# A change to a kernel

A Trainium2 kernel in raw Bass for eight cores. Each change is traced through the code before it is run; then its result is given, and at the end why.

## The inputs

From the reference program:

~~~python
D_MODEL = 1024
BATCH = 8
SEQ = 2048
DEPTH = 1
HEAD_DIM = 64
NSA_HEADS = 8
NSA_KV_GROUPS = 2
NSA_HPG = NSA_HEADS // NSA_KV_GROUPS
FOX_HEADS = 8
NSA_WIDTH = NSA_HEADS * HEAD_DIM
FOX_WIDTH = FOX_HEADS * HEAD_DIM
NSA_KV_WIDTH = NSA_KV_GROUPS * HEAD_DIM
CMP_BLOCK = 32
CMP_STRIDE = 16
CMP_HIDDEN = 128
SEL_BLOCK = 64
N_SELECT = 16
WINDOW = 512
Q_BLOCK = 128
SEL_Q_BLOCK = 32
D_FF = 4 * D_MODEL
NORM_EPS = 1e-6
NEG_INF = -1e30
FORCE_SCORE = 1e9
IN_SIZES = (NSA_WIDTH,) + (NSA_KV_WIDTH,) * 6 + (3 * NSA_HEADS, FOX_WIDTH, FOX_WIDTH, FOX_WIDTH, FOX_HEADS)
IN_WIDTH = sum(IN_SIZES)
IN_OFFSETS = tuple(int(o) for o in np.cumsum(IN_SIZES)[:-1])
kernel_name = "hybrid_nsa_fox_gated_block"
def setup_inputs(seed: int = 0) -> dict:
    key = jax.random.key(seed)
    ks = jax.random.split(key, 20)
    L = DEPTH
    nrm = lambda k, shape, fan: jax.random.normal(k, shape, jnp.float32) * fan ** -0.5
    gain = lambda k, shape: 1.0 + 0.01 * jax.random.normal(k, shape, jnp.float32)
    return {
        "x": jax.random.normal(ks[0], (BATCH, SEQ, D_MODEL), jnp.float32),
        "norm_mix": gain(ks[1], (L, D_MODEL)),
        "w_in": nrm(ks[2], (L, D_MODEL, IN_WIDTH), D_MODEL),
        "cmp_pos_k": 0.1 * jax.random.normal(ks[3], (L, CMP_BLOCK, HEAD_DIM), jnp.float32),
        "cmp_w1_k": nrm(ks[4], (L, CMP_BLOCK * HEAD_DIM, CMP_HIDDEN), CMP_BLOCK * HEAD_DIM),
        "cmp_w2_k": nrm(ks[5], (L, CMP_HIDDEN, HEAD_DIM), CMP_HIDDEN),
        "cmp_pos_v": 0.1 * jax.random.normal(ks[6], (L, CMP_BLOCK, HEAD_DIM), jnp.float32),
        "cmp_w1_v": nrm(ks[7], (L, CMP_BLOCK * HEAD_DIM, CMP_HIDDEN), CMP_BLOCK * HEAD_DIM),
        "cmp_w2_v": nrm(ks[8], (L, CMP_HIDDEN, HEAD_DIM), CMP_HIDDEN),
        "fox_f_bias": jax.random.uniform(ks[9], (L, FOX_HEADS), jnp.float32, 1.0, 6.0),
        "w_branch_nsa": nrm(ks[10], (L, NSA_WIDTH, D_MODEL), NSA_WIDTH),
        "w_branch_fox": nrm(ks[11], (L, FOX_WIDTH, D_MODEL), FOX_WIDTH),
        "w_merge_gate": nrm(ks[12], (L, D_MODEL, 2 * D_MODEL), D_MODEL),
        "b_merge_gate": 0.01 * jax.random.normal(ks[13], (L, 2 * D_MODEL), jnp.float32),
        "w_out": nrm(ks[14], (L, D_MODEL, D_MODEL), D_MODEL),
        "norm_mlp": gain(ks[15], (L, D_MODEL)),
        "w_up": nrm(ks[16], (L, D_MODEL, D_FF), D_MODEL),
        "w_down": nrm(ks[17], (L, D_FF, D_MODEL), D_FF),
        "norm_final": gain(ks[18], (D_MODEL,)),
    }
~~~

## The kernel

This version passes the check below. Parts that the changes do not touch are left out, as marked.

~~~python
import numpy as np
from contextlib import ExitStack
import concourse.bass as bass
import concourse.mybir as mybir
from concourse.bass_utils import run_bass_kernel_spmd
F32 = mybir.dt.float32
BF16 = mybir.dt.bfloat16
AF = mybir.ActivationFunctionType
ALU = mybir.AluOpType
NEG = -30000.0
T = 2048
D = 1024
NSLOT = 4
BLK = {}
_names = (['W1K', 'W1V', 'KV', 'TM', 'QN'] + ['FOX%d' % p for p in range(4)] + ['MG%d' % j for j in range(4)]
          + ['BR0', 'BR1', 'OUT0', 'OUT1'] + ['UP%d' % f for f in range(8)] + ['DOWN%d' % f for f in range(8)])
for _i, _n in enumerate(_names):
    BLK[_n] = _i
NBLK = len(_names)
PIECES = {'TM': [(0, 2304)], 'KV': [(1024 * j, 1024 * j + 1024) for j in range(4)]}
STREAM = ['TM', 'KV', 'QN', 'W1V', 'FOX0', 'FOX1', 'X2', 'X3', 'FOX2', 'FOX3']
STREAM += ['MG0', 'BR0', 'MG1', 'MG2', 'BR1', 'MG3', 'OUT0', 'OUT1', 'UP0']
# ... lines 23 to 25 left out
def _std_block(W):
    W = np.asarray(W, np.float32)
    if W.shape[1] < 512:
        Wp = np.zeros((W.shape[0], 512), np.float32)
        Wp[:, :W.shape[1]] = W
        W = Wp
    return W.reshape(8, 128, 512).transpose(1, 0, 2).reshape(128, 4096)
def _w1_block(w1):
    a = np.asarray(w1, np.float32).reshape(32, 64, 128).transpose(1, 0, 2)
    return np.concatenate([a, a], 0).reshape(128, 4096)
# ... lines 36 to 66 left out
    gfin = np.ascontiguousarray(np.broadcast_to(np.asarray(inp['norm_final'], np.float32)[None, :], (128, 1024)))
    gmlp = np.ascontiguousarray(np.broadcast_to(np.asarray(inp['norm_mlp'][0], np.float32)[None, :], (128, 1024)))
    prm = np.zeros((128, 249), np.float32)
# ... lines 70 to 80 left out
def host_consts():
    C = {}
# ... lines 83 to 104 left out
    V = (valid & ~forced).astype(np.float32)
# ... lines 106 to 119 left out
    for tg in range(4):
# ... lines 121 to 137 left out
CONST_SHAPES = {'c_tri': [128, 384], 'c_topk': [128, 512], 'c_overlap': [128, 32], 'c_identf': [128, 384],
                'c_qx': [8, 36, T], 'c_kcx': [4, 36, 128], 'c_kx': [2, 36, T], 'c_one': [6, T]}
CONST_SHAPES_F32 = ('c_topk', 'c_identf')
LAG = 4
COOL = 8
DEPTH = 3
NPT = 8
NXS = 6
MM = 0.2157
GE, LT = 128, 0
FRING = [0, 1, 2, 6, 7]
def plan_front():
    order, groups, todo, ring = [], [], [], [0]
    def group(kind, bank=None):
        if bank is None:
            ring[0] += 1
            bank = FRING[ring[0] % 5]
        order.append(('group', len(groups)))
        groups.append({'kind': kind, 'bank': bank})
# ... lines 157 to 191 left out
    for c, tg in ((0, 2), (1, 2), (0, 3)):
# ... lines 193 to 198 left out
    before = {}
# ... lines 200 to 210 left out
def diag_tiles(tg):
    b = 4 * tg
    return [([(b, 0, 512)], [(0, GE, 128)]), ([(b + 1, 128, 384), (b + 3, 384, 128)], [(0, GE, 128), (384, GE, 128)]), ([(b + 2, 256, 256)], [(0, GE, 128)])]
def causal_tiles(tg):
    return [([(i, 0, 512)], []) for i in range(4 * tg)] + diag_tiles(tg)
def window_tiles(tg):
    if tg == 0:
        return diag_tiles(0)
    b = 4 * tg
    tl = [([(b, 0, 512)], [(0, GE, 128)])]
    for j in range(3):
        n = 128 * (j + 1)
        tl.append(([(b - 4 + j, 0, n), (b + j + 1, n, 512 - n)], [(n - 128, LT, 256)]))
    return tl + [([(b - 1, 0, 512)], [(384, LT, 128)])]
class Filler:
    def __init__(self, early, late):
        self.early, self.late = early, late
        self.groups = []
    def cost(self):
        return sum(c for name, costs in self.groups for c in costs)
def plan_attention():
    tiles, units, held, mark = [], [], [0, 0, 0], {}
    def o_bank(first, count, nb=3):
        b = min(range(nb), key=lambda b: held[b])
        assert held[b] <= first
        held[b] = first + count
        return b
# ... lines 238 to 267 left out
    def sel(g, hl, tg, nb=3):
        mark.setdefault(('sel', g, tg), len(tiles))
        cl = causal_tiles(tg)
        tiles.extend(unit(cl, 'sel', 65, o_bank(len(tiles), len(cl), nb), True, g=g, hl=hl, tg=tg))
        mark['selend', g] = len(tiles)
    for tg in range(4):
# ... lines 274 to 305 left out
        for tg in (2, 3):
            sel(1, hl, tg, nb)
    stage = [0] * 4
    cmp_end = mark['cwend', 1]
    last_end = []
    for p in range(4):
        stage.append(len(tiles))
        for a in range(2):
            for tg in range(4):
                cl = causal_tiles(tg)
                tiles.extend(unit(cl, 'fox', 65, o_bank(len(tiles), len(cl), 2), True, p=p, a=a, tg=tg))
                if 2 * p + a == 7:
                    last_end.append(len(tiles))
    stage.append(len(tiles))
    for t, d in enumerate(tiles):
# ... lines 321 to 323 left out
    def filler(early, late):
        fillers.append(Filler(early, late))
        return fillers[-1].groups
    G = filler(0, mark['cw', 1] - 6)
    G.append((('sums', 0), [0.2]))
    for tg in range(4):
        for c in range(2):
            G.append((('qn', c, tg), [MM] * 8))
            if c == 0 and tg < 2:
                G.append((('sums', tg + 1), [0.1]))
    G.append((('free', 'QN'), [0.0]))
    for g in range(2):
# ... lines 336 to 338 left out
        for j, tg in enumerate((2, 3)):
            for s in range(13):
# ... lines 341 to 343 left out
                at_ += 1
            assert at_ + LAG + 3 < mark['sel', g, tg] - 9
            filler(at_ + LAG + 3, mark['sel', g, tg] - 9).append((('rows', g, tg), [0.25]))
    def fox_fill(p, early, late):
        G = filler(early, late)
        G.append((('aug', p), [0.0]))
        for tg in range(4):
            for w in range(2):
                G.append((('fqk', p, tg, w), [MM] * 8))
        for i in range(4):
            G.append((('fv', p, i), [0.057] * 32))
    def ot_fill(c0, nch, early, tgs=(0, 1, 2, 3)):
        G = filler(early, 1 << 30)
        for tg in tgs:
            for c in range(c0, c0 + nch):
                G.append((('ot', c, tg), [0.24]))
    fox_fill(0, mark['cwend', 0], stage[4] - 8)
    fox_fill(1, mark['cwend', 0], stage[5] - 8)
    fox_fill(2, mark['selend', 0] + 4, stage[6] - 8)
    fox_fill(3, stage[4] + 4, stage[7] - 8)
    tiles[stage[6] - 1]['post'] += [('free', 'X2'), ('free', 'X3')]
    ot_fill(0, 4, stage[4] + 6)
    ot_fill(4, 3, stage[7] + 4)
    for tg in range(3):
        ot_fill(7, 1, last_end[tg] + 4, (tg,))
    G = filler(stage[8] - 6, 1 << 30)
    for a in range(2):
        G.append((('mg', a), [MM] * 8))
    steps, state = [], {'open': None, 'credit': 0.0, 'end': -9, 'bank': 0}
    n = len(tiles)
    early_stage = cmp_end + LAG + 2
    groups = []
    def emit_one(t, force=False):
        f = state['open']
        if f is None:
            if not force and t < early_stage and t < state['end'] + COOL:
                return None
            for f_ in fillers:
                if f_.groups and f_.early <= t:
                    f = f_
                    break
            if f is None:
                return None
            state['open'] = f
            kind = f.groups[0][0]
            if kind[0] not in ('free', 'aug') and kind != ('sums', 2):
                if min(t, n - 1) < early_stage:
                    bank = 7
                else:
# ... lines 393 to 404 left out
        if not costs:
            f.groups.pop(0)
            if kind[0] == 'fv' and kind[2] == 3:
                steps.append(('free', 'FOX%d' % kind[1]))
            state['open'] = None
# ... lines 410 to 415 left out
    def finish(t):
        steps.append(('value', t))
        steps.extend(tiles[t]['post'])
# ... lines 419 to 451 left out
class Waits:
    def __init__(self, engine):
        self.engine = engine
        self.had = {}
    def wait_ge(self, sem, value):
        if value > self.had.get(sem.num, 0):
            self.had[sem.num] = value
            self.engine.wait_ge(sem, value)
class Chain:
    def __init__(self, sem, waits):
        self.sem, self.waits, self.n = sem, waits, 0
    def inc(self, instruction):
        self.n += 1
        instruction.then_inc(self.sem, 1)
    def wait_ge(self):
        self.waits.wait_ge(self.sem, self.n)
def build_program():
    nc = bass.Bass('TRN2', target_bir_lowering=False)
    x_d = nc.dram_tensor('x', [T, D], F32, kind='ExternalInput').ap()
    wall_d = nc.dram_tensor('wall', [NBLK, 128, 4096], F32, kind='ExternalInput').ap()
    prm_d = nc.dram_tensor('prm', [128, 249], F32, kind='ExternalInput').ap()
    gfin_d = nc.dram_tensor('gfin', [128, 1024], F32, kind='ExternalInput').ap()
    gmlp_d = nc.dram_tensor('gmlp', [128, 1024], F32, kind='ExternalInput').ap()
    cd = {}
    for name, shp in CONST_SHAPES.items():
        cd[name] = nc.dram_tensor(name, shp, F32 if name in CONST_SHAPES_F32 else BF16, kind='ExternalInput').ap()
    out_d = nc.dram_tensor('out', [T, D], F32, kind='ExternalOutput').ap()
    front, fgroups, fat, flast = plan_front()
    tiles, units, agroups, steps, mark, stage = plan_attention()
    NT, NG = len(tiles), len(agroups)
# ... lines 482 to 484 left out
    for kind, *a in steps:
# ... lines 486 to 490 left out
        elif kind == 'imp':
            imp_no[a[0]] = len(imp_no) + 1
            if units[a[0]]['hl'] > 0:
                imp_add_no[a[0]] = len(imp_add_no) + 1
        elif kind == 'exp' and tiles[a[0]]['cuts']:
            cut_no[a[0]] = len(cut_no) + 1
    staged = [n for n, gr in enumerate(agroups) if gr['kind'][0] in ('qn', 'fqk')]
# ... lines 498 to 502 left out
    gholder = {6: ('unit', holder[2]), 7: ('front', flast[7])}
    for n, gr in enumerate(agroups):
        gr['before'] = gholder[gr['bank']]
        gholder[gr['bank']] = ('group', n)
    with ExitStack() as ctx:
        def sem(name):
            return ctx.enter_context(nc.semaphore(name))
        def sbt(name, shape, dt_):
            return ctx.enter_context(nc.sbuf_tensor(name, shape, dt_))
        x_in = [sem('x_in%d' % b) for b in range(NXS)]
        prm_in, ident_in, tri_in, rows_in, topk_in, qxb_in = (sem(n) for n in ('prm_in', 'ident_in', 'tri_in', 'rows_in', 'topk_in', 'qxb_in'))
        slot_in = [sem('slot_in%d' % s) for s in range(NSLOT)]
        kv_in = [sem('kv_in%d' % j) for j in range(4)]
        w1k_in, gmlp_in, gfin_in = sem('w1k_in'), sem('gmlp_in'), sem('gfin_in')
        zero_in = [[sem('zero_in%d%d' % (g, hl)) for hl in range(4)] for g in range(2)]
        sel_in = [[sem('sel_in%d%d' % (g, j)) for j in range(2)] for g in range(2)]
        aug_in = [sem('aug_in%d' % p) for p in range(4)]
        staged_in = [sem('staged_in%d' % b) for b in range(2)]
        h_in = [sem('h_in%d' % i) for i in range(16)]
        vt_in = [sem('vt_in%d' % i) for i in range(16)]
        out_sent = [sem('out_sent%d' % b) for b in range(4)]
        turned, fronted, scored, valued, filled = (sem(n) for n in ('turned', 'fronted', 'scored', 'valued', 'filled'))
        last_turned, merge_mm, tail_mm = sem('last_turned'), sem('merge_mm'), sem('tail_mm')
        xn_set, front_by_act, gelu_exp, gate_exp, decay_set, exped = (sem(n) for n in ('xn_set', 'front_by_act', 'gelu_exp', 'gate_exp', 'decay_set', 'exped'))
        sig_set, squared, rstd_set, relu_set, act_step = (sem(n) for n in ('sig_set', 'squared', 'rstd_set', 'relu_set', 'act_step'))
        sums_zero, small_set, u_set, front_by_dve, gelu_sum, gelu_set, vc_one, gate_set = (sem(n) for n in (
            'sums_zero', 'small_set', 'u_set', 'front_by_dve', 'gelu_sum', 'gelu_set', 'vc_one', 'gate_set'))
        cut_set, unit_out, imp_out, sel_set, taken, split_set, last_ot = (sem(n) for n in ('cut_set', 'unit_out', 'imp_out', 'sel_set', 'taken', 'split_set', 'last_ot'))
        merged, resid, sq_sum, vn_set, up_set, ost_set, dve_step = (sem(n) for n in ('merged', 'resid', 'sq_sum', 'vn_set', 'up_set', 'ost_set', 'dve_step'))
        ident_set, ones_set, added, imp_added, prepped, fv1_one, pool_step = (sem(n) for n in (
            'ident_set', 'ones_set', 'added', 'imp_added', 'prepped', 'fv1_one', 'pool_step'))
        uT_t = sbt('uT', [128, 8 * T], BF16)
        uT = uT_t[:, :].rearrange('p (c t) -> p c t', c=8)
        arena = sbt('arena', [128, NSLOT * 4096], BF16)
        identb = sbt('identb', [128, 128], BF16)
        identf = sbt('identf', [128, 384], F32)
        trib = sbt('trib', [128, 384], BF16)
        capb = trib[:, 256:384]
        prm = sbt('prm_s', [128, 249], F32)
        RG_BYTES = 143552
        RG = sbt('RG', [128, RG_BYTES // 2], BF16)
        banks = [ctx.enter_context(nc.psum_tensor('bank%d' % i, [128, 512], F32)) for i in range(8)]
        class Carver:
            def __init__(self, off=0):
                self.off = off
            def alloc(self, dims, dt_):
                n = 1
                for d_ in dims:
                    n *= d_
                nb = n * (4 if dt_ == F32 else 2)
                nb = (nb + 63) // 64 * 64
                assert self.off + nb <= RG_BYTES, (self.off, nb)
                ap = RG[:, self.off // 2:(self.off + nb) // 2]
                self.off += nb
# ... lines 557 to 564 left out
        def slot_ap(pos):
            s = pos % NSLOT
            return arena[:, s * 4096:(s + 1) * 4096]
        def weights(name, k):
            return slot_ap(STREAM.index(name)).rearrange('p (k n) -> p k n', k=k)
        loads_before = {}
        slot_loads = [0] * NSLOT
        for pos, name in enumerate(STREAM):
            if name in BLK and name != 'KV':
                slot_loads[pos % NSLOT] += 16
            loads_before[name] = slot_loads[pos % NSLOT]
        def loaded(name):
            return slot_in[STREAM.index(name) % NSLOT], loads_before[name]
# ... lines 578 to 582 left out
        QN = [qnA, qnB]
# ... lines 584 to 602 left out
        PT = [cv.alloc([512], BF16) for _ in range(NPT)]
# ... lines 604 to 637 left out
        FQ = [fq, [px[0][:, a, :] for a in range(2)], qnA[0:2], qnB[0:2]]
        FK = [fk, [px[1][:, a, :] for a in range(2)], qnA[2:4], qnB[2:4]]
        FV = [fv0, fv1, vwaug, vsaug]
# ... lines 641 to 648 left out
        hst = [cv2.alloc([16, 16], F32) for _ in range(4)]
# ... lines 650 to 652 left out
        NVN = 6
        vn = [cv3.alloc([1024], BF16) for _ in range(NVN)]
        cv4 = Carver(32768 + 65536)
        gfin = cv4.alloc([1024], F32)
        ost = [cv4.alloc([1024], F32) for _ in range(4)]
        aT = [oT[:, 0:4, :], oT[:, 4:8, :]]
        HS = slice(0, 512), slice(512, 1024)
        merge = [(m, tg) for m in range(8) for tg in range(4)]
        def merge_banks(n):
            return lead_banks + [1, 2] if n == 0 else [3, 4, 5, 0] if n % 2 else [6, 7, 1, 2]
# ... lines 663 to 670 left out
        tail_at = {k: q for q, k in enumerate(tail)}
        resid_no, relu_no = {}, {}
# ... lines 673 to 701 left out
        def final_step(kind):
            return 31 if kind[0] == 'fv' else 7 if kind[0] in ('qn', 'fqk', 'mg') else 0
        def landed(kind):
            m = stage_no[gat[kind]]
            return staged_in[m % 2], 32 * (m // 2 + 1)
        def token_rows(t_):
            return slice(t_ * 128, (t_ + 1) * 128)
        def token_group(tg):
            return slice(tg * 512, (tg + 1) * 512)
        def tensor_program(pe):
            w = Waits(pe)
            def front_free(gr):
                if gr['before'] is not None:
                    b = fgroups[gr['before']]
                    w.wait_ge(front_by_act, b['act'])
                    w.wait_ge(front_by_dve, b['dve'])
            def product(bank, cols, n, lhsT, rhs, sig):
                for k in range(n):
                    i = pe.matmul(out=banks[bank][:, 0:cols], lhsT=lhsT(k), rhs=rhs(k), start=k == 0, stop=k == n - 1)
                i.then_inc(sig, 1)
# ... lines 722 to 800 left out
            def unit_values(u):
                if u['kind'] == 'fox':
                    w.wait_ge(taken, gat['fv', u['p'], u['tg']] + 1)
                    if u['p'] == 1:
                        w.wait_ge(fv1_one, 1)
                elif u['kind'] == 'cmp':
                    w.wait_ge(vc_one, u['g'] + 1)
                else:
                    w.wait_ge(front_by_dve, fgroups[fat['tm', 15]]['dve'])
                    w.wait_ge(ones_set, 13)
            def unit_free(u):
                if u['before'] is None:
                    gr = fgroups[flast[4 + u['bank']]] if 4 + u['bank'] in flast else None
                    if gr is not None:
                        w.wait_ge(front_by_act, gr['act'])
                        w.wait_ge(front_by_dve, gr['dve'])
                elif u['before'] in imp_no:
                    w.wait_ge(imp_out, imp_no[u['before']])
                else:
                    w.wait_ge(unit_out, unit_no[u['before']])
            def group_free(gr):
                what, n = gr['before']
                if what == 'front':
                    w.wait_ge(front_by_act, fgroups[n]['act'])
                    w.wait_ge(front_by_dve, fgroups[n]['dve'])
                elif what == 'unit':
                    w.wait_ge(unit_out, unit_no[n])
                else:
                    w.wait_ge(taken, n + 1)
            def keys_queries(u):
                g, hl, tg = u.get('g'), u.get('hl'), u['tg']
                if u['kind'] == 'fox':
                    return lambda i: FK[u['p']][u['a']][0:70, i * 128:(i + 1) * 128], FQ[u['p']][u['a']][0:70, :]
                if u['kind'] == 'cmp':
                    return lambda i: kcmpaug[g][tg][0:100, :], QN[g][hl][0:100, :]
                aug = ksaug if u['kind'] == 'sel' else kwaug
                return lambda i: aug[g][0:100, i * 128:(i + 1) * 128], QN[g][hl][0:100, :]
            def values(u):
                if u['kind'] == 'fox':
                    return lambda i: FV[u['p']][:, i, u['a'], :]
                if u['kind'] == 'cmp':
                    return lambda i: vcmpaug[u['g']]
                return lambda i: (vsaug if u['kind'] == 'sel' else vwaug)[:, i, u['g'], :]
# ... lines 844 to 924 left out
            def outputs_done(c, tg):
                for u in units:
                    if u['tg'] != tg:
                        continue
                    if u['kind'] == 'fox':
                        if 4 + u['p'] == c:
                            w.wait_ge(unit_out, unit_no[u['u']])
                    elif (4 * u['g'] + u['hl']) // 2 == c and u['u'] in add_no:
                        w.wait_ge(added, add_no[u['u']])
            def turn_outputs(bank, c, tg):
                ptb = banks[bank][:, :].bitcast(BF16)
                for s in range(4):
                    i = pe.transpose(out=ptb[:, s * 128:(s + 1) * 128], in_=otm[:, 4 * tg + s, c * 128:(c + 1) * 128], identity=identb[:, :])
                return i
# ... lines 939 to 948 left out
            for n, (m, tg) in enumerate(merge):
# ... lines 950 to 953 left out
                if n > 0:
                    w.wait_ge(sig_set, 2 * n - 2)
                    if n == 1:
                        for ob in range(2):
# ... lines 958 to 969 left out
            for q, (kind, *a) in enumerate(tail):
                bank = tail_banks[q % 8]
                if q < 8:
                    n, s = 30 + q // 4, q % 4
                    if s < 2:
                        w.wait_ge(sig_set, 2 * n + s + 1)
                    else:
                        w.wait_ge(merged, 3 * n + s - 1)
                elif q - 8 in resid_no:
                    w.wait_ge(resid, resid_no[q - 8])
                else:
                    w.wait_ge(relu_set, relu_no[q - 8])
                if kind == 'out':
                    i, j = a
# ... lines 984 to 995 left out
                else:
                    fbs, i, j = a
                    w.wait_ge(*loaded('DOWN%d' % fbs[-1]))
                    w.wait_ge(*loaded('DOWN%d' % fbs[0]))
                    w.wait_ge(up_set, relu_no[tail_at['up', fbs[-1], i // 4, 3]])
                    product(bank, 512, 4 * len(fbs), lambda k: aT[fbs[k // 4] % 2][:, k % 4, token_rows(i)],
                            lambda k: weights('DOWN%d' % fbs[k // 4], 4)[:, k % 4, HS[j]], tail_mm)
        def scalar_program(act):
# ... lines 1004 to 1007 left out
            for kind, n in front:
# ... lines 1009 to 1013 left out
                elif kind == 'B':
# ... lines 1015 to 1020 left out
                    step.wait_ge()
                    act.activation(out=xn[n % 4], in_=xs[n % NXS], func=AF.Copy, scale=r).then_inc(xn_set, 1)
                elif kind == 'group':
                    gr = fgroups[n]
                    if not gr['act'] or gr['kind'][0] == 'cmp':
                        if gr['kind'] in (('cmp', 0, 1), ('cmp', 1, 1)):
                            j = gr['kind'][1]
                            w.wait_ge(front_by_dve, fgroups[fat['bias',]]['dve'])
                            for g in range(2):
                                src, cs = banks[fgroups[fat['cmp', j, g]]['bank']][:, 0:127], slice((2 * j + g) * 128, (2 * j + g) * 128 + 127)
                                w.wait_ge(fronted, fat['cmp', j, g] + 1)
                                act.activation(out=gx0[:, cs], in_=src, func=AF.Identity, bias=cbias[:, j:j + 1])
                                act.activation(out=gx1[:, cs], in_=src, func=AF.Square, bias=cbias[:, j:j + 1]).then_inc(front_by_act, 1)
                            if j == 1:
                                w.wait_ge(gelu_sum, 1)
                                step.inc(act.activation(out=live(gx1), in_=live(gx1), func=AF.Exp, scale=-1.5957691216057308 * 0.044715))
                                step.wait_ge()
                                step.inc(act.activation(out=live(gx1), in_=live(gx1), func=AF.Ln, bias=1.0))
                                step.wait_ge()
                                act.activation(out=live(gx1), in_=live(gx1), func=AF.Exp, scale=-1.0).then_inc(gelu_exp, 1)
                        continue
                    w.wait_ge(fronted, n + 1)
# ... lines 1043 to 1045 left out
                    else:
                        c, tg = gr['kind'][1:]
                        act.activation(out=qnA[2 * c][0:64, token_group(tg)], in_=banks[gr['bank']][0:64, :], func=AF.Copy, scale=0.125).then_inc(front_by_act, 1)
            w.wait_ge(front_by_dve, fgroups[fat['tm', 15]]['dve'])
            act.activation(out=ga, in_=ga, func=AF.Exp, scale=-1.0).then_inc(gate_exp, 1)
            step.inc(act.activation(out=spx.rearrange('p (h i) -> p i h', h=8), in_=gates[:, :, 24:32], func=AF.Exp, scale=-1.0))
            step.wait_ge()
            act.activation(out=spx, in_=spx, func=AF.Ln, bias=1.0).then_inc(decay_set, 1)
            for t in range(NT):
                d = tiles[t]
                w.wait_ge(scored, t + 1)
                act.activation(out=PT[t % NPT][:, 0:d['cols']], in_=banks[t % 4][:, 0:d['cols']], func=AF.Exp).then_inc(exped, 1)
            w.wait_ge(exped, NT)
            w.wait_ge(valued, NT)
            for n, (m, tg) in enumerate(merge):
                for s, bias in enumerate((prm[:, 8 + m:9 + m], prm[:, 241 + m:242 + m])):
                    w.wait_ge(merge_mm, (s if n == 0 else 4 * n + s) + 1)
                    w.wait_ge(merged, 3 * (n - 1) + s + 1)
                    act.activation(out=sAB[s], in_=banks[merge_banks(n)[s]][:, :], func=AF.Sigmoid, bias=bias).then_inc(sig_set, 1)
            def inv_rms(i, k):
                w.wait_ge(sq_sum, k)
                step.inc(act.activation(out=hst[2][:, i, 0:1], in_=hst[2][:, i, 0:1], func=AF.Ln, scale=1.0 / D, bias=prm[:, 240:241]))
                step.wait_ge()
                act.activation(out=hst[3][:, i, 0:1], in_=hst[2][:, i, 0:1], func=AF.Exp, scale=-0.5).then_inc(rstd_set, 1)
            def square_sum(q, i, j, base=0):
                w.wait_ge(resid, resid_no[q])
                w.wait_ge(squared, base + 2 * i + j - 1)
                act.activation(out=sAB[j], in_=h[:, i, HS[j]], func=AF.Square, accum_out=hst[j][:, i, 0:1]).then_inc(squared, 1)
            w.wait_ge(merged, 96)
            for q, (kind, *a) in enumerate(tail):
                if kind == 'out':
                    i, j = a
                    if j == 0 and i >= 1:
                        inv_rms(i - 1, i)
                    square_sum(q, i, j)
                    if (i, j) == (15, 1):
                        inv_rms(15, 16)
                elif kind == 'up':
                    r = relu_no[q]
                    w.wait_ge(tail_mm, q + 1)
                    w.wait_ge(up_set, r - 2)
                    w.wait_ge(squared, 32)
                    act.activation(out=sAB[a[2] % 2], in_=banks[tail_banks[q % 8]][:, :], func=AF.Relu).then_inc(relu_set, 1)
                elif len(a[0]) == 2:
                    fbs, i, j = a
                    w.wait_ge(up_set, 128)
                    square_sum(q, i, j, 32)
                    if j == 0 and i >= 1:
                        inv_rms(i - 1, 16 + i)
            inv_rms(15, 32)
        def live(t_):
            return t_.rearrange('p (a b) -> p a b', a=4)[:, :, 0:127]
        def vector_program(dve):
            w = Waits(dve)
            step = Chain(dve_step, w)
            def halves(bank, dsts, tg, scale, a_from, sig):
                for a in range(a_from, 2):
                    src, dst = banks[bank][a * 64:(a + 1) * 64, :], dsts[a][0:64, token_group(tg)]
                    if scale == 1.0:
                        i = dve.tensor_copy(out=dst, in_=src)
                    else:
                        i = dve.tensor_scalar(out=dst, in0=src, scalar1=scale, scalar2=None, op0=ALU.mult)
                i.then_inc(sig, 1)
            dve.memset(ap=ss, constant=0.0).then_inc(sums_zero, 1)
            w.wait_ge(prm_in, 16)
            dve.tensor_copy(out=w2b, in_=prm[:, 112:240]).then_inc(small_set, 1)
            dve.tensor_copy(out=posb[0:64, :], in_=prm[0:64, 48:112]).then_inc(small_set, 1)
            for kind, n in front:
                if kind == 'C':
                    ptb = banks[3 + n % 3][:, :].bitcast(BF16)
                    w.wait_ge(turned, n + 1)
                    dve.tensor_tensor(out=uT[:, :, token_rows(n)], in0=ptb.rearrange('p (c t) -> p c t', c=8),
                                      in1=prm[:, 0:8].unsqueeze(2).to_broadcast([128, 8, 128]), op=ALU.mult).then_inc(u_set, 1)
                if kind != 'group':
                    continue
                gr = fgroups[n]
                what, bank = gr['kind'], gr['bank']
                if what == ('cmp', 1, 1):
                    w.wait_ge(front_by_act, gr['act'])
                    dve.scalar_tensor_tensor(out=live(gx1), in0=live(gx1), scalar=1.0 / 0.044715, in1=live(gx0), op0=ALU.add, op1=ALU.mult).then_inc(gelu_sum, 1)
                if what == ('qn', 0, 3):
                    w.wait_ge(gelu_exp, 1)
                    dve.tensor_tensor(out=live(ghb), in0=live(gx1), in1=live(gx0), op=ALU.mult).then_inc(gelu_set, 1)
                if not gr['dve']:
                    continue
                w.wait_ge(fronted, n + 1)
                if what[0] == 'tm':
                    it = what[1]
                    dve.tensor_copy(out=vall[:, it, :, 0:64], in_=banks[bank][:, 0:256].rearrange('p (g d) -> p g d', g=4))
                    dve.tensor_tensor(out=gates[:, it, :], in0=banks[bank][:, 256:288], in1=prm[:, 16:48], op=ALU.add).then_inc(front_by_dve, 1)
                elif what[0] == 'kv':
                    halves(bank, (ksaug, kwaug)[what[2] - 2], what[1], 1.0, 0, front_by_dve)
                elif what[0] == 'qn':
                    halves(bank, qnA[2 * what[1]:2 * what[1] + 2], what[2], 0.125, 1, front_by_dve)
                elif what[0] == 'bias':
                    dve.tensor_scalar(out=cbias, in0=banks[bank][:, 0:2], scalar1=1.0, scalar2=None, op0=ALU.mult).then_inc(front_by_dve, 1)
                elif what[0] == 'kcmp':
                    dve.tensor_copy(out=kcmpall[what[1]][0:64, :, 0:127], in_=banks[bank][0:64, 0:127].unsqueeze(1).to_broadcast([64, 4, 127])).then_inc(front_by_dve, 1)
# ... lines 1144 to 1148 left out
            w.wait_ge(gate_exp, 1)
            dve.tensor_scalar(out=ga, in0=ga, scalar1=1.0, scalar2=None, op0=ALU.add).then_inc(gate_set, 1)
            n_post = 0
            def reciprocal_of_sums(ob):
                r = rec[n_post % 2]
                step.inc(dve.reciprocal(out=r, in_=Obv[ob][:, :, 64]))
                step.wait_ge()
                return r
            def unit_end(u):
                ob, tg = u['bank'], u['tg']
                w.wait_ge(valued, u['end'])
                if u['kind'] == 'fox':
                    r = reciprocal_of_sums(ob)
                    c = 512 + (2 * u['p'] + u['a']) * 64
                    dve.tensor_tensor(out=otm[:, 4 * tg:4 * tg + 4, c:c + 64], in0=Obv[ob][:, :, 0:64], in1=r.unsqueeze(2).to_broadcast([128, 4, 64]), op=ALU.mult).then_inc(unit_out, 1)
                    return
                c = u['g'] * 4 + u['hl']
# ... lines 1166 to 1178 left out
                else:
                    to = tmpos[add_no[u['u']] % 2]
                    w.wait_ge(added, add_no[u['u']] - 2)
                dve.tensor_tensor(out=to, in0=Obv[ob][:, :, 0:64], in1=fs.unsqueeze(2).to_broadcast([128, 4, 64]), op=ALU.mult).then_inc(unit_out, 1)
            def importance(u):
                ob, tg, g = u['bank'], u['tg'], u['g']
                w.wait_ge(valued, u['end'])
                r = reciprocal_of_sums(ob)
                if u['hl'] == 0:
                    to = impacc[:, 4 * tg - 8:4 * tg - 4, g, :]
                else:
                    to = tmpi[imp_add_no[u['u']] % 2]
                    w.wait_ge(imp_added, imp_add_no[u['u']] - 2)
                dve.tensor_tensor(out=to, in0=Obv[ob][:, :, 65:97], in1=r.unsqueeze(2).to_broadcast([128, 4, 32]), op=ALU.mult).then_inc(imp_out, 1)
            def top_step(g, j, s):
                i, op = 4 * j + s // 3, s % 3
# ... lines 1195 to 1205 left out
            def fill_end(n):
# ... lines 1207 to 1211 left out
                if kind == ('sums', 0):
                    step.inc(dve.tensor_copy(out=tsum, in_=banks[bank][:, 0:128]))
                    step.wait_ge()
                    dve.tensor_tensor_scan(out=cref, data0=identf[:, 128:256], data1=tsum, initial=0.0, op0=ALU.mult, op1=ALU.add).then_inc(taken, 1)
                elif kind == ('sums', 1):
                    step.inc(dve.tensor_copy(out=cbias2[:, 0:1], in_=banks[bank][:, 0:1]))
# ... lines 1218 to 1223 left out
                elif kind[0] in ('qn', 'fqk'):
                    m = stage_no[n]
                    w.wait_ge(staged_in[m % 2], 32 * (m // 2))
                    if kind[0] == 'qn' or kind[3] == 0:
                        dve.tensor_scalar(out=staging[m % 2], in0=banks[bank][:, :], scalar1=0.125, scalar2=None, op0=ALU.mult).then_inc(taken, 1)
                    else:
                        dve.tensor_copy(out=staging[m % 2], in_=banks[bank][:, :]).then_inc(taken, 1)
# ... lines 1231 to 1265 left out
            for n, (m, tg) in enumerate(merge):
                bank_c, bank_d = merge_banks(n)[2:]
                for s, (bank, to) in enumerate(((bank_c, t1), (bank_d, t2))):
                    w.wait_ge(sig_set, 2 * n + s + 1)
                    w.wait_ge(merge_mm, 4 * n + s + 3)
                    w.wait_ge(merged, 3 * n)
                    dve.tensor_tensor(out=to, in0=sAB[s], in1=banks[bank][:, :], op=ALU.mult).then_inc(merged, 1)
                w.wait_ge(merged, 3 * n + 2)
                dve.tensor_tensor(out=yT[:, m, token_group(tg)], in0=t1, in1=t2, op=ALU.add).then_inc(merged, 1)
            def residual(q, i, j):
                w.wait_ge(tail_mm, q + 1)
                dve.tensor_tensor(out=h[:, i, HS[j]], in0=h[:, i, HS[j]], in1=banks[tail_banks[q % 8]][:, :], op=ALU.add).then_inc(resid, 1)
            def add_squares(i, base):
                w.wait_ge(squared, base + 2 * i + 2)
                dve.tensor_tensor(out=hst[2][:, i, 0:1], in0=hst[0][:, i, 0:1], in1=hst[1][:, i, 0:1], op=ALU.add).then_inc(sq_sum, 1)
            def v_scale(i):
                w.wait_ge(gmlp_in, 16)
                w.wait_ge(rstd_set, i + 1)
                if i >= NVN:
                    w.wait_ge(vt_in[i - NVN], 16)
                dve.scalar_tensor_tensor(out=vn[i % NVN], in0=h[:, i, :], scalar=hst[3][:, i, 0:1], in1=gmlp, op0=ALU.mult, op1=ALU.mult).then_inc(vn_set, 1)
            def final_tile(i):
                w.wait_ge(gfin_in, 16)
                w.wait_ge(rstd_set, 16 + i + 1)
                w.wait_ge(out_sent[i % 4], 32 * (i // 4))
                for j in range(2):
                    dve.scalar_tensor_tensor(out=ost[i % 4][:, HS[j]], in0=h[:, i, HS[j]], scalar=hst[3][:, i, 0:1], in1=gfin[:, HS[j]], op0=ALU.mult, op1=ALU.mult).then_inc(ost_set, 1)
            for j in range(2):
                dve.memset(ap=hst[j], constant=0.0)
            for q, (kind, *a) in enumerate(tail):
                if kind == 'out':
                    i, j = a
                    if j == 0 and i >= 1:
                        add_squares(i - 1, 0)
                    w.wait_ge(h_in[i], 16)
                    residual(q, i, j)
                    if j == 0 and i >= 2:
                        v_scale(i - 2)
                    if (i, j) == (15, 1):
                        add_squares(15, 0)
                        v_scale(14)
                        v_scale(15)
                elif kind == 'up':
                    fb, tg, c = a
                    w.wait_ge(relu_set, relu_no[q])
                    dve.tensor_tensor(out=aT[fb % 2][:, c, token_group(tg)], in0=sAB[c % 2], in1=sAB[c % 2], op=ALU.mult).then_inc(up_set, 1)
                else:
                    fbs, i, j = a
                    residual(q, i, j)
                    if len(fbs) == 2 and j == 0:
                        if i >= 1:
                            add_squares(i - 1, 32)
                        if i >= 2:
                            final_tile(i - 2)
            final_tile(14)
            add_squares(15, 32)
            final_tile(15)
        def gpsimd_program(pool):
            w = Waits(pool)
            step = Chain(pool_step, w)
            def load(name):
                pos = STREAM.index(name)
                if pos >= NSLOT:
                    w.wait_ge(*done_with(STREAM[pos - NSLOT]))
                if name == 'UP1':
                    w.wait_ge(vt_in[15], 16)
                for n, (c0, c1) in enumerate(PIECES.get(name, [(0, 4096)])):
                    pool.dma_start(out=slot_ap(pos)[:, c0:c1], in_=wall_d[BLK[name], :, c0:c1]).then_inc(kv_in[n] if name == 'KV' else slot_in[pos % NSLOT], 16)
            load('TM')
            step.inc(pool.memset(ap=identb[:, :], constant=1.0))
            step.wait_ge()
            pool.affine_select(out=identb[:, :], in_=identb[:, :], pattern=[[1, 128]], compare_op=ALU.is_equal, fill=0.0, base=0, channel_multiplier=-1).then_inc(ident_set, 1)
            load('KV')
            load('QN')
            for ap in (vall, fv0):
                pool.memset(ap=ap[:, :, :, 64:65], constant=1.0).then_inc(ones_set, 1)
            pool.memset(ap=selb[:, 0:64], constant=0.0).then_inc(ones_set, 1)
            for g in range(2):
                for tg in range(4):
                    pool.memset(ap=kcmpaug[g][tg][0:64, 127:128], constant=0.0).then_inc(ones_set, 1)
                pool.memset(ap=vcmpaug[g], constant=0.0).then_inc(ones_set, 1)
            for kind, n in front:
                if kind == 'w1k':
                    w.wait_ge(x_in[n % NXS], 16 * (n // NXS + 1))
                    pool.dma_start(out=w1kb, in_=wall_d[BLK['W1K'], :, :]).then_inc(w1k_in, 16)
                elif kind == 'w1v':
                    w.wait_ge(x_in[n % NXS], 16 * (n // NXS + 1))
# ... lines 1353 to 1357 left out
            for kind, *a in steps:
                if kind == 'unit' and a[0] in add_no:
                    u = units[a[0]]
                    c = u['g'] * 4 + u['hl']
                    dst = otm[:, 4 * u['tg']:4 * u['tg'] + 4, c * 64:(c + 1) * 64]
                    w.wait_ge(unit_out, unit_no[a[0]])
                    pool.tensor_tensor(out=dst, in0=dst, in1=tmpos[add_no[a[0]] % 2], op=ALU.add).then_inc(added, 1)
                elif kind == 'imp' and a[0] in imp_add_no:
                    u = units[a[0]]
                    dst = impacc[:, 4 * u['tg'] - 8:4 * u['tg'] - 4, u['g'], :]
                    w.wait_ge(imp_out, imp_no[a[0]])
                    pool.tensor_tensor(out=dst, in0=dst, in1=tmpi[imp_add_no[a[0]] % 2], op=ALU.add).then_inc(imp_added, 1)
                elif kind == 'prep':
                    g = a[0]
                    w.wait_ge(topk_in, 16)
                    w.wait_ge(sel_set, 2 * g)
                    w.wait_ge(imp_added, 6 * (g + 1))
                    step.inc(pool.tensor_tensor(out=score, in0=impacc[:, :, g, :], in1=topkV, op=ALU.mult))
                    step.wait_ge()
                    pool.tensor_tensor(out=score, in0=score, in1=topkC, op=ALU.add).then_inc(prepped, 1)
                elif (kind, *a) == ('aug', 1):
                    w.wait_ge(split_set, 1)
                    pool.memset(ap=fv1[:, :, :, 64:65], constant=1.0).then_inc(fv1_one, 1)
                elif kind == 'free':
                    freed.append(a[0])
                    while STREAM[at_ - NSLOT] in freed:
                        if STREAM[at_] in BLK:
                            load(STREAM[at_])
                        at_ += 1
            for name in STREAM[at_:]:
                load(name)
        def sync_program(sp):
            w = Waits(sp)
            def x_tile(i):
                if i >= NXS:
                    w.wait_ge(xn_set, i - NXS + 1)
                sp.dma_start(out=xs[i % NXS], in_=x_d[token_rows(i), :]).then_inc(x_in[i % NXS], 16)
            x_tile(0)
            sp.dma_start(out=prm[:, :], in_=prm_d).then_inc(prm_in, 16)
            for i in range(1, NXS):
                x_tile(i)
            for kind, n in front:
                if kind == 'A' and n >= NXS:
                    x_tile(n)
                elif kind == 'consts':
                    sp.dma_start(out=identf[:, :], in_=cd['c_identf']).then_inc(ident_in, 16)
                    sp.dma_start(out=trib[:, :], in_=cd['c_tri']).then_inc(tri_in, 16)
                    for g in range(2):
                        sp.dma_start(out=ksaug[g][64:100, :], in_=cd['c_kx'][0]).then_inc(rows_in, 16)
                        sp.dma_start(out=kwaug[g][64:100, :], in_=cd['c_kx'][1]).then_inc(rows_in, 16)
                        for tg in range(4):
                            sp.dma_start(out=kcmpaug[g][tg][64:100, :], in_=cd['c_kcx'][tg]).then_inc(rows_in, 16)
                        w.wait_ge(ones_set, 8 + 5 * g)
                        sp.dma_start(out=vcmpaug[g][:, 65:97], in_=cd['c_overlap']).then_inc(rows_in, 16)
                    for hl in range(4):
                        sp.dma_start(out=qnA[hl][64:100, :], in_=cd['c_qx'][hl]).then_inc(rows_in, 16)
# ... lines 1414 to 1416 left out
            for kind, *a in steps:
                if kind == 'zero':
                    g, hl = a
                    w.wait_ge(scored, mark['rows', g, hl])
                    sp.dma_start(out=QN[g][hl][64:96, 0:1024], in_=cd['c_kx'][1, 0:32, 0:1024]).then_inc(zero_in[g][hl], 16)
                elif kind == 'fill' and agroups[a[0]]['kind'][0] == 'rows':
                    g, tg = agroups[a[0]]['kind'][1:]
                    w.wait_ge(taken, a[0] + 1)
                    for hl in range(1, 4):
                        sp.dma_start(out=QN[g][hl][64:96, token_group(tg)], in_=QN[g][0][64:96, token_group(tg)]).then_inc(sel_in[g][tg - 2], 16)
                elif kind == 'fill' and a[0] in stage_no and a[1] == 7:
                    of = agroups[a[0]]['kind']
                    m = stage_no[a[0]]
# ... lines 1430 to 1437 left out
                        w.wait_ge(filled, gat['qn', 1, 3] + 1)
                    elif p >= 2:
                        w.wait_ge(scored, mark['selend', 0] if p == 2 else stage[4])
                    for a_ in range(2):
                        hh = 2 * p + a_
                        sp.dma_start(out=FQ[p][a_][67:70, :], in_=cd['c_one'][0:3]).then_inc(aug_in[p], 16)
                        sp.dma_start(out=FK[p][a_][64:67, :], in_=cd['c_one'][3:6]).then_inc(aug_in[p], 16)
                        for j in range(3):
                            sp.dma_start(out=FQ[p][a_][64 + j:65 + j, :], in_=a123[j][16 * hh:16 * hh + 16, :]).then_inc(aug_in[p], 16)
                            sp.dma_start(out=FK[p][a_][67 + j:68 + j, :], in_=a123[j][16 * hh:16 * hh + 16, :]).then_inc(aug_in[p], 16)
            w.wait_ge(valued, NT)
            for i in range(16):
                if i == 9:
                    w.wait_ge(last_turned, 1)
                sp.dma_start(out=h[:, i, :], in_=x_d[token_rows(i), :]).then_inc(h_in[i], 16)
            w.wait_ge(merge_mm, 128)
            sp.dma_start(out=gmlp, in_=gmlp_d).then_inc(gmlp_in, 16)
            for i in range(16):
                w.wait_ge(vn_set, i + 1)
                sp.dma_start(out=vT[:, :, token_rows(i)], in_=vn[i % NVN], transpose=True).then_inc(vt_in[i], 16)
            w.wait_ge(tail_mm, 32)
            sp.dma_start(out=gfin, in_=gfin_d).then_inc(gfin_in, 16)
            for i in range(16):
                for j in range(2):
                    w.wait_ge(ost_set, 2 * i + j + 1)
                    sp.dma_start(out=out_d[token_rows(i), HS[j]], in_=ost[i % 4][:, HS[j]]).then_inc(out_sent[i % 4], 16)
            for b in range(4):
                w.wait_ge(out_sent[b], 128)
        with nc.Block() as block:
            block.tensor(tensor_program)
            block.scalar(scalar_program)
            block.vector(vector_program)
            block.gpsimd(gpsimd_program)
            block.sync(sync_program)
    return nc
_CACHE = {}
def kernel(**inputs):
    import ml_dtypes
    wall, prm, gfin, gmlp = host_weights(inputs)
    C = host_consts()
    base = {"wall": wall, "prm": prm, "gfin": gfin, "gmlp": gmlp}
    for k, v in C.items():
        base[k] = v.astype(np.float32) if k in ('c_topk', 'c_identf') else v.astype(ml_dtypes.bfloat16)
    x = np.asarray(inputs['x'], np.float32)
    in_maps = []
    for b in range(8):
        m = dict(base)
        m['x'] = np.ascontiguousarray(x[b])
        in_maps.append(m)
# ... lines 1487 to 1491 left out
~~~

## The check

Each version is built for the chip and then run in the instruction-level simulator with its race detector on. The run must end, and the outputs must be finite and agree with the reference within bounds. A version can fail by a data race, a semaphore race, a deadlock, NaN or inf, wrong values, a read of memory that it has not written, or a refusal by the build. The simulator fills memory that was never written with NaN and refuses most reads of bytes that still belong to an earlier tile.

## Change 1, to the kernel above

~~~diff
--- before.py
+++ after.py
@@ -365,7 +365,7 @@
     ot_fill(0, 4, stage[4] + 6)
     ot_fill(4, 3, stage[7] + 4)
     for tg in range(3):
-        ot_fill(7, 1, last_end[tg] + 4, (tg,))
+        ot_fill(7, 1, last_end[tg] + LAG + 3, (tg,))
     G = filler(stage[8] - 6, 1 << 30)
     for a in range(2):
         G.append((('mg', a), [MM] * 8))
@@ -524,11 +524,13 @@
         turned, fronted, scored, valued, filled = (sem(n) for n in ('turned', 'fronted', 'scored', 'valued', 'filled'))
         last_turned, merge_mm, tail_mm = sem('last_turned'), sem('merge_mm'), sem('tail_mm')
         xn_set, front_by_act, gelu_exp, gate_exp, decay_set, exped = (sem(n) for n in ('xn_set', 'front_by_act', 'gelu_exp', 'gate_exp', 'decay_set', 'exped'))
-        sig_set, squared, rstd_set, relu_set, act_step = (sem(n) for n in ('sig_set', 'squared', 'rstd_set', 'relu_set', 'act_step'))
+        sig_set, squared, rstd_set, relu_set, last_set, act_step = (sem(n) for n in ('sig_set', 'squared', 'rstd_set', 'relu_set', 'last_set', 'act_step'))
         sums_zero, small_set, u_set, front_by_dve, gelu_sum, gelu_set, vc_one, gate_set = (sem(n) for n in (
             'sums_zero', 'small_set', 'u_set', 'front_by_dve', 'gelu_sum', 'gelu_set', 'vc_one', 'gate_set'))
         cut_set, unit_out, imp_out, sel_set, taken, split_set, last_ot = (sem(n) for n in ('cut_set', 'unit_out', 'imp_out', 'sel_set', 'taken', 'split_set', 'last_ot'))
         merged, resid, sq_sum, vn_set, up_set, ost_set, dve_step = (sem(n) for n in ('merged', 'resid', 'sq_sum', 'vn_set', 'up_set', 'ost_set', 'dve_step'))
+        half_sum, last_gained = sem('half_sum'), sem('last_gained')
+        gained = sem('gained')
         ident_set, ones_set, added, imp_added, prepped, fv1_one, pool_step = (sem(n) for n in (
             'ident_set', 'ones_set', 'added', 'imp_added', 'prepped', 'fv1_one', 'pool_step'))
         uT_t = sbt('uT', [128, 8 * T], BF16)
@@ -1092,7 +1094,19 @@
                     square_sum(q, i, j, 32)
                     if j == 0 and i >= 1:
                         inv_rms(i - 1, 16 + i)
-            inv_rms(15, 32)
+                    if (i, j) == (15, 0):
+                        w.wait_ge(gained, 1)
+                        w.wait_ge(rstd_set, 31)
+                        act.activation(out=ost[2][:, HS[1]], in_=ost[2][:, HS[1]], func=AF.Copy, scale=hst[3][:, 14, 0:1]).then_inc(last_set, 1)
+            w.wait_ge(half_sum, 1)
+            w.wait_ge(squared, 64)
+            step.inc(act.activation(out=hst[2][:, 15, 0:1], in_=hst[1][:, 15, 0:1], func=AF.Ln, scale=1.0 / D, bias=hst[2][:, 15, 0:1]))
+            step.wait_ge()
+            act.activation(out=hst[3][:, 15, 0:1], in_=hst[2][:, 15, 0:1], func=AF.Exp, scale=-0.5).then_inc(rstd_set, 1)
+            w.wait_ge(gained, 2)
+            w.wait_ge(last_gained, 1)
+            w.wait_ge(rstd_set, 32)
+            act.activation(out=ost[3][:, HS[1]], in_=ost[3][:, HS[1]], func=AF.Copy, scale=hst[3][:, 15, 0:1]).then_inc(last_set, 1)
         def live(t_):
             return t_.rearrange('p (a b) -> p a b', a=4)[:, :, 0:127]
         def vector_program(dve):
@@ -1317,9 +1331,17 @@
                             add_squares(i - 1, 32)
                         if i >= 2:
                             final_tile(i - 2)
-            final_tile(14)
-            add_squares(15, 32)
-            final_tile(15)
+                    if len(fbs) == 2 and (i, j) == (15, 1):
+                        w.wait_ge(squared, 63)
+                        dve.tensor_scalar(out=hst[2][:, 15, 0:1], in0=hst[0][:, 15, 0:1], scalar1=1.0 / D, scalar2=prm[:, 240:241], op0=ALU.mult, op1=ALU.add).then_inc(half_sum, 1)
+            w.wait_ge(out_sent[3], 96)
+            dve.tensor_tensor(out=ost[3][:, HS[1]], in0=h[:, 15, HS[1]], in1=gfin[:, HS[1]], op=ALU.mult).then_inc(last_gained, 1)
+            w.wait_ge(rstd_set, 31)
+            w.wait_ge(out_sent[2], 96)
+            dve.scalar_tensor_tensor(out=ost[2][:, HS[0]], in0=h[:, 14, HS[0]], scalar=hst[3][:, 14, 0:1], in1=gfin[:, HS[0]], op0=ALU.mult, op1=ALU.mult).then_inc(ost_set, 1)
+            w.wait_ge(rstd_set, 32)
+            w.wait_ge(gained, 2)
+            dve.tensor_scalar(out=ost[3][:, HS[0]], in0=ost[3][:, HS[0]], scalar1=hst[3][:, 15, 0:1], scalar2=None, op0=ALU.mult).then_inc(ost_set, 1)
         def gpsimd_program(pool):
             w = Waits(pool)
             step = Chain(pool_step, w)
@@ -1386,6 +1408,11 @@
                         at_ += 1
             for name in STREAM[at_:]:
                 load(name)
+            w.wait_ge(gfin_in, 16)
+            for i, j in ((14, 1), (15, 0)):
+                w.wait_ge(resid, resid_no[tail_at['down', (6, 7), i, j]])
+                w.wait_ge(out_sent[i % 4], 96)
+                pool.tensor_tensor(out=ost[i % 4][:, HS[j]], in0=h[:, i, HS[j]], in1=gfin[:, HS[j]], op=ALU.mult).then_inc(gained, 1)
         def sync_program(sp):
             w = Waits(sp)
             def x_tile(i):
@@ -1459,7 +1486,12 @@
             sp.dma_start(out=gfin, in_=gfin_d).then_inc(gfin_in, 16)
             for i in range(16):
                 for j in range(2):
-                    w.wait_ge(ost_set, 2 * i + j + 1)
+                    if i < 14:
+                        w.wait_ge(ost_set, 2 * i + j + 1)
+                    elif j == 0:
+                        w.wait_ge(ost_set, i + 15)
+                    else:
+                        w.wait_ge(last_set, i - 13)
                     sp.dma_start(out=out_d[token_rows(i), HS[j]], in_=ost[i % 4][:, HS[j]]).then_inc(out_sent[i % 4], 16)
             for b in range(4):
                 w.wait_ge(out_sent[b], 128)
~~~

### Trace

1. The hunks, in order.
   - `ot_fill(7, 1, last_end[tg] + LAG + 3, (tg,))`: with `LAG = 4`, the early bound moves from `last_end[tg] + 4` to `+ 7` for tg 0..2.
   - New semaphores: `last_set`, `half_sum`, `last_gained`, `gained`.
   - Scalar program: after the `(15, 0)` square it scales `ost[2][:, HS[1]]` in place. The final `inv_rms(15, 32)` becomes an `Ln` whose bias is `hst[2][:, 15, 0:1]`, an `Exp`, and a scaling of `ost[3][:, HS[1]]`.
   - Vector program: `final_tile(14)`, `add_squares(15, 32)` and `final_tile(15)` go. A `half_sum` operation, a `last_gained` product and two half-tile outputs come in.
   - GpSimd program: two products into `ost[2][:, HS[1]]` and `ost[3][:, HS[0]]`.
   - Sync program: different waits for tiles 14 and 15.

2. Filler bound. `causal_tiles(3)` has 12 + 3 = 15 tiles, so `last_end[2]` is NT - 15 and its new early bound is NT - 8; the `mg` filler starts at `stage[8] - 6` = NT - 6. `emit_one` is partly left out, so its exact placement is not visible. The transposes become ready later than before, and `outputs_done` still waits `unit_out` and `added` by number. The printed lines show no fault.

3. Semaphore number. The printed list adds up to roughly 125 before the change; four more leave it far under the 256 per core. No tensors are added.

4. Counts for the output DMAs. `final_tile(i - 2)` runs for i = 2..15, which is tiles 0..13, so `ost_set` reaches 28. The two new Vector outputs make 29 and 30. Sync waits `i + 15`: 29 for tile 14 and 30 for tile 15. For j = 1 it waits `last_set` at 1 and 2, and Scalar increments it exactly twice. Each `out_sent` still ends at 4 * 2 * 16 = 128. The counts agree.

5. Reuse of `ost`. Tiles 2, 6, 10 bring `out_sent[2]` to 96; tiles 3, 7, 11 bring `out_sent[3]` to 96. Can a later DMA meet those waits early? Tile 14's first half needs `ost_set` 29, which Vector issues only after its own `out_sent[2]` 96. Tile 15 follows the same pattern with `out_sent[3]`. So 96 means all six earlier DMAs landed, and no semaphore race appears.

6. GpSimd. It waits `gfin_in` 16, then `resid_no` of `('down', (6, 7), 14, 1)`, then `out_sent[2]` 96, and writes SBUF only. The second trip uses (15, 0) and `out_sent[3]`. The construction of `tail` is left out, so the key's spelling cannot be checked; `len(a[0]) == 2` and the block names fit it. All operands are in SBUF, which suits that engine. Readers: Scalar waits `gained` 1 before `ost[2]`, and Vector waits `gained` 2 before `ost[3][:, HS[0]]`. Both are closed.

7. Scalar at (15, 0). `inv_rms(14, 31)` needs `sq_sum` 31, given by `add_squares(14, 32)` at Vector's (15, 0). It raises `rstd_set` to 31, and `w.wait_ge(rstd_set, 31)` covers the read of `hst[3][:, 14, 0:1]`. `gained` 1 depends on the residual of (14, 1) and on tile 10's DMAs, both earlier. There is no cycle with the later (15, 1) square.

8. Row 15 statistics. The (15, 0) square is increment 32 + 31 = 63, and Vector waits `squared` 63 before reading `hst[0][:, 15, 0:1]`. It forms sum0 / D + `prm[:, 240:241]`. Scalar waits `half_sum` 1 and `squared` 64 and takes `Ln(sum1 / D + that)`, which equals the old log of the mean plus epsilon. One immediate and one pointer scalar in a Vector instruction is consistent with the Trainium skill's "DVE: scalar operands, raw-bit mode, write accounting and state across instructions", which gives the immediate as fp32 whatever the other scalar is. The `Ln` has bias and output in the same column, one element per partition. `step` orders the `Exp` behind it. The first pass's use of `hst[2][:, 15]` lies behind Vector's `rstd_set` 16. Values hold.

9. No hang is visible. Vector's `squared` 63 needs only Scalar's (15, 0). Scalar's last wait needs `half_sum`, `gained` 2, `last_gained` 1, and `rstd_set` 32 which it raises itself. Vector's wait for `out_sent[3]` 96 concerns tile 11, written at (13, 0).

10. The `last_gained` product: `dve.tensor_tensor(out=ost[3][:, HS[1]], in0=h[:, 15, HS[1]], in1=gfin[:, HS[1]], ...)`. Who writes `h[:, 15, HS[1]]` last? `residual(q, 15, 1)` on Vector itself, whose only signal is `.then_inc(resid, 1)`. Does anything on Vector wait for that write before the read?
    - After it comes `w.wait_ge(squared, 63)`. That increment is the (15, 0) square, which waited only for the (15, 0) residual, one half earlier.
    - Then the `half_sum` operation, which does not touch `h`.
    - Then `w.wait_ge(out_sent[3], 96)`, which is about tile 11.
    - `gfin_in` and `vt_in` were waited for before, and do not depend on this write.
    So none of Vector's waits between the write and the read follows from the (15, 1) residual.

11. Did the removed code have such a wait? `final_tile(15)` waited `rstd_set` 32, which came from `sq_sum` 32, which came from `squared` 64, which came from a square that waited for the (15, 1) residual. The rewrite moved the read of `h[:, 15, HS[1]]` ahead of that chain.

12. Does the queue order itself close it? The Trainium skill's "VectorE: DVE Perf Modes" says that the drain does not make a same-engine read-after-write safe. It also reports that one intervening Vector instruction removed the stale read on silicon, and here `half_sum` lies between. That describes measured values, not an order that a race detector must credit. This kernel puts a wait even behind an intervening instruction: `square_sum` waits `squared` at `base + 2 * i + j - 1` so that the write of the same `sAB[j]` two squares earlier is finished, although the other half's square ran in between. The `Chain` class and `w.wait_ge(merged, 3 * n)` show the same discipline. The read in step 10 has no such wait.

13. Other Vector reads at the end: `h[:, 14, HS[0]]` stands behind `rstd_set` 31, and `ost[3][:, HS[0]]` behind `gained` 2. `gfin` was waited for in `final_tile`. GpSimd's and Scalar's reads of `h` wait for `resid`. Only the `last_gained` product is exposed.

14. Weighing. The arithmetic, counts and progress hold. The one fault met is a write and a read of `h[:, 15, 512:1024]` on Vector with no semaphore between, which a detector of unordered accesses should report. The remaining doubt is whether the detector credits the intervening instruction; with in-order execution the values themselves would come out right. The forecast is a data race at the `last_gained` product.

Verdict before the run: it fails with a data race (chance of passing: 23 in 100).

### Result

The version failed with a data race.

~~~text
RaceCondition: Single-core race (core 0)
READ(RG) without proper synchronization with prior op WRITE(RG) which is DVE instruction #1371, but this READ is only synchronized with DVE instructions through #1367.
Prior Instruction I-16033 : DVE TensorTensor out=[dt.float32@RG_set+24064:[[35888, 128], [1, 512]]] in=[dt.float32@RG_set+24064:[[35888, 128], [1, 512]], dt.float32@bank0_set:[[512, 128], [1, 512]]] op=AluOpType.add  update:S[resid]++1
Current Instruction I-16037 : DVE TensorTensor out=[dt.float32@RG_set+29184:[[35888, 128], [1, 512]]] in=[dt.float32@RG_set+24064:[[35888, 128], [1, 512]], dt.float32@RG_set+25088:[[35888, 128], [1, 512]]] op=AluOpType.mult  update:S[last_gained]++1
~~~

## Trying a fix

Step 10 found it. I-16033, DVE #1371, is the residual add that writes h[:, 15, HS[1]]; I-16037 is the `last_gained` product, synchronized only through #1367. The product needs a wait for the `resid` count of the (15, 1) residual, placed directly before it.

~~~diff
--- before.py
+++ after.py
@@ -1336,4 +1336,5 @@
                         dve.tensor_scalar(out=hst[2][:, 15, 0:1], in0=hst[0][:, 15, 0:1], scalar1=1.0 / D, scalar2=prm[:, 240:241], op0=ALU.mult, op1=ALU.add).then_inc(half_sum, 1)
             w.wait_ge(out_sent[3], 96)
+            w.wait_ge(resid, resid_no[tail_at['down', (6, 7), 15, 1]])
             dve.tensor_tensor(out=ost[3][:, HS[1]], in0=h[:, 15, HS[1]], in1=gfin[:, HS[1]], op=ALU.mult).then_inc(last_gained, 1)
             w.wait_ge(rstd_set, 31)
~~~

The wait reaches the increment that the (15, 1) residual itself raises, so the product's read follows that write. That residual precedes the wait on Vector, so no cycle arises. The key has the form that the GpSimd program already used in a version that built. A second fault could still lie in the later in-place scalings or in row 15's statistics, but their waits recount correctly, so a pass is likely. Chance of passing: 90 in 100.

The patched version passed the check.

The pass confirms that a Vector wait on the `resid` count of its own (15, 1) add orders the pair. It does not show what a chip does, where the patched version was not run. This is a cure: one wait, which holds the product back until that add completes and leaves the rest of the change. Placing the product behind `w.wait_ge(rstd_set, 32)` would also order it, but would give up forming it before row 15's scale is ready.

## Why change 1 failed

The deciding rule behind the message is that a read on the same engine, as on Vector here, needs, short of an explicit drain between the two, a wait that follows from the write. Before the change `final_tile(15)` had one, since `rstd_set` 32 rests on a square that waited for the residual.

Harm on a chip is unclear. The Trainium skill's "VectorE: DVE Perf Modes" says that the drain does not make a read-after-write safe, yet reports that one intervening Vector instruction, as `half_sum` is here, removed the stale read. This pair was not run on a chip.

The trace in hindsight. Steps 10 and 11 decided it, and both hold. Recounted and right: about 125 semaphores before the change, 28 then 30 for `ost_set`, 63 and 64 for `squared`, 31 for `sq_sum`, and NT - 8 for the filler bound.

The first result settles the doubt in step 12: the detector does not credit the intervening `half_sum`. The remark in step 14 that the values would come out right was not tested. Step 2 leaned on the partly unseen `emit_one` and step 6 on the unseen `tail`; the patched version passed with both in place, and its own wait uses a key of the spelling that step 6 could not check.

To carry over. When a change moves a read ahead of a semaphore chain, check that a wait before it still follows from the last write of those bytes, even where the same engine, as Vector here, made that write; a count that covers only the previous half-tile does not.
